# A change to a kernel

A Trainium2 kernel in raw Bass. Each change is traced through the code before it is run; then its result is given, and at the end why.

## The inputs

From the reference program:

~~~python
D_MODEL = 1024
BATCH = 1
SEQ = 256
DEPTH = 2
N_MIXERS = 2
N_LAYERS_A = (DEPTH + 1) // 2
N_LAYERS_B = DEPTH // 2
A_HEADS = 4
A_QK_DIM = D_MODEL // (2 * A_HEADS)
A_V_DIM = D_MODEL // A_HEADS
A_CHUNK = 128
A_HQ = A_HEADS * A_QK_DIM
A_HV = A_HEADS * A_V_DIM
A_IN_COLS = 2 * A_HQ + 2 * A_HV + 2 * A_HEADS
B_HEADS = 8
B_HEAD_DIM = D_MODEL // (2 * B_HEADS)
B_V_DIM = 2 * B_HEAD_DIM
B_ROT_DIM = B_HEAD_DIM // 4
ROPE_THETA = 500000.0
Q_BLOCK = 128
B_IN_COLS = 3 * D_MODEL
N_EXPERTS = 16
N_GROUPS = 4
EXPERTS_PER_GROUP = N_EXPERTS // N_GROUPS
TOP_K = 2
D_EXPERT = 512
MOE_BLOCK = 128
EPS = 1e-6
RW_HEADS = 8
RW_HEAD = 64
RW_DIM = RW_HEADS * RW_HEAD
RW_LORA_W = 64
RW_LORA_A = 64
RW_LORA_G = 128
RW_SPLITS = [RW_DIM, 2 * RW_DIM, 3 * RW_DIM, 3 * RW_DIM + RW_LORA_W,
             3 * RW_DIM + RW_LORA_W + RW_LORA_A]
SG_GROUPS = 4
SG_CHUNK = 128
SG_GROUP_DIM = 128
SG_DIM = SG_GROUPS * SG_GROUP_DIM
AB_IN_DIM = AB_SHIFT_DIM + 2 * SG_DIM
MLA_HEADS = 16
def setup_inputs(seed=0):
    out = dict(first_inputs(seed))
    for name, value in second_inputs(seed + 1).items():
        if name != "x":
            out[name + "_2"] = value
    return out
def setup_inputs(seed=0):
    import zlib
    import numpy as np
    out = dict(_drawn_inputs(seed))
    spreads = {}
    factors = {'a_h_norm': 3.146,
     'b_q_norm': 5.425,
     'b_k_norm': 7.773,
     'b_lam_k1': 2.699,
     'b_lam_k2': 3.351,
     'b_o_norm': 3.678,
     'rw_w2_2': 8.0,
     'rw_a0_2': 2.877,
     'rw_k_k_2': 8.0,
     'rw_k_a_2': 4.887,
     'rw_gn_g_2': 8.0,
     'rw_gn_b_2': 7.707,
     'sg_ln_g_2': 8.0,
     'sg_ln_b_2': 8.0,
     'sg_b_2': 2.749,
     'mla_q_norm_2': 8.0,
     'mla_kv_norm_2': 8.0,
     'moe_b_group_2': 8.0,
     'moe_b_expert_2': 8.0}
    for name, (base, spread) in spreads.items():
        noise = np.random.default_rng([zlib.crc32(name.encode()), seed]).standard_normal(out[name].shape)
        drawn = base * np.exp(spread * noise) if base else spread * noise
        out[name] = jnp.asarray(drawn.astype(out[name].dtype))
    for name, factor in factors.items():
        out[name] = (out[name] * factor).astype(out[name].dtype)
    return out
~~~

## The kernel

This version passes the check below. Parts that the changes do not touch are left out, as marked.

~~~python
from contextlib import ExitStack, contextmanager
import math
import numpy as np
import concourse.bass as bass
from concourse import mybir
F32 = mybir.dt.float32
I32 = mybir.dt.int32
ALU = mybir.AluOpType
ACT = mybir.ActivationFunctionType
AX_X = mybir.AxisListType.X
P = 128
D = 1024
KT = D // P
S = 256
TT = S // P
RING = 6
# ... lines 17 to 29 left out
CAP = 64
NARROW = 32
FIXED = 2
MAXLEFT = 14
def shape_constants():
# ... lines 35 to 59 left out
    sel = np.zeros((P, 4 * P))
# ... lines 61 to 76 left out
    names, at, parts = {}, 0, []
# ... lines 78 to 108 left out
def stage(nc, tag, names):
    names = names.split()
    with ExitStack() as held:
        sems = [held.enter_context(nc.semaphore(f"{tag}_{n}", num=STAGE_SEM0 + i)) for i, n in enumerate(names)]
        with nc.Block() as block:
            yield (block, *sems)
        nc.all_engine_barrier(sems_to_clear=range(STAGE_SEM0, STAGE_SEM0 + len(names)))
def linker(eng, sem):
    count = [0]
    def link(ins):
        count[0] += 1
        ins.then_inc(sem, 1)
        eng.wait_ge(sem, count[0])
    return link
def marker(eng, sem):
    count = [0]
# ... lines 125 to 133 left out
class Chip:
    def __init__(self, nc, t, ctx, cnames):
        self.nc, self.t = nc, t
        def sb(name, shape, dt=F32):
            return ctx.enter_context(nc.sbuf_tensor(name, shape, dt))
        self.ring = sb("ring", [P, RING, SLOT])
        self.X = sb("X", [P, KT, S])
        self.H = sb("H", [P, KT, S])
        self.big = sb("scratch", [P, NBUF * BUF])
        self.B = [self.big[:, i * BUF:(i + 1) * BUF] for i in range(NBUF)]
        self.PS = ctx.enter_context(nc.psum_tensor("PS", [P, 8, BANK], F32))
        self.vec = sb("vec", [P, NVEC])
        self.mod = sb("mod", [P, 96])
        self.small = sb("small", [P, 64])
        self.route = sb("route", [P, 136 + S])
        self.later_in = ctx.enter_context(nc.semaphore("later_in"))
        self.later = 0
        self.left = sb("left", [1, 64], I32)
        self.act_rows = sb("act_rows", [P, 512])
        self.ada_win = sb("ada_windows", [P, KT, 63])
        self.ada_ones = sb("ada_ones", [P, 63])
        self.ident = sb("ident", [P, P])
        self.ones = sb("ones", [P, P])
        self.ones64 = sb("ones64", [P, P])
        self.consts = t["consts"]
        self.cnames = cnames
        self.slot_loaded = [ctx.enter_context(nc.semaphore(f"slot_loaded{i}")) for i in range(RING)]
        self.slot_free = [ctx.enter_context(nc.semaphore(f"slot_free{i}")) for i in range(RING)]
        self.plan = []
        self.used = 0
        self.spare_loaded = [ctx.enter_context(nc.semaphore(f"spare_loaded{i}")) for i in range(3)]
        self.spare_plan = []
        self.dynamic = set()
        self.pending = []
        self.spare_used = 0
    def v(self, name, j=0, w=1):
        at, _ = VCOL[name]
        return self.vec[:, at + j:at + j + w]
    def const(self, name):
        at, w = self.cnames[name]
        return self.consts[:, at:at + w]
    def row(self, name, j=0, w=None):
        at, ww = RCOL[name]
        w = ww if w is None else w
        return self.t["rows"][0:1, at + j:at + j + w].to_broadcast([P, w])
    def unit(self, u):
        _, a, b = self.plan[u].shape
        return self.ring[:, u % RING, 0:a * b].rearrange("p (a b) -> p a b", b=b)
# ... lines 182 to 192 left out
        x, at = self.spare_plan[self.spare_used][i]
# ... lines 194 to 199 left out
    def catch_up(self, sp, most=RING):
# ... lines 201 to 209 left out
    out, at = [], 0
# ... lines 211 to 216 left out
def project(C, tag, tiles, units, evict, on="act", nb=4, loads=(), late={}, late_evict=None,
            vector=None, vector_end=None, scalar_at={}, tensor_at={}, tensor_end=None, vector_at={}):
    nc = C.nc
    u0 = C.used
# ... lines 221 to 224 left out
    with stage(nc, tag, "chain summed evicted late_evicted aside reply landed") as (
# ... lines 226 to 240 left out
        def _(pe):
            seen = -1
            for i, (u, pairs, M, N) in enumerate(tiles):
# ... lines 244 to 252 left out
                for k, (lhsT, rhs) in enumerate(pairs):
                    sides = lhsT if isinstance(lhsT, list) else [lhsT]
# ... lines 255 to 296 left out
def cm_tiles(C, u, x, cols=None, m=P, kt=KT, at=0):
# ... lines 298 to 301 left out
def tm_tiles(C, u, x, kt=KT, cols=slice(None)):
# ... lines 303 to 305 left out
def norm(C, tag, src, groups, per, mat, n, eps, sq, out, post=None, affine=None, center=None, floor=None,
# ... lines 307 to 309 left out
    src, sq = v(src), v(sq)
# ... lines 311 to 423 left out
class Router:
    def __init__(self, outputs, groups):
        self.outputs, self.groups = outputs, groups
# ... lines 427 to 434 left out
def modulated_norm(C, tag, gain, shift, scale, loads=(), before=None, ahead=(), router=None):
# ... lines 436 to 443 left out
def layer_norm(C, tag, src, g, b, loads=(), before=None, ahead=(), router=None):
# ... lines 445 to 447 left out
def ada_unit(C, pe, at, u, last_u=23):
# ... lines 449 to 460 left out
        last = C.nc.vector.tensor_scalar(acc, w[:, k, :], c, None, ALU.mult) if k == 0 else \
# ... lines 462 to 467 left out
        last = C.nc.tensor.matmul(C.PS[:, bank, at + j:at + j + 1], fold[:, j * P:(j + 1) * P], C.ones[:, 0:1],
                                  start=True, stop=True)
# ... lines 470 to 474 left out
def begin(C):
# ... lines 476 to 479 left out
    first = [(C.vec[:, :], t["vec"]), (C.ident[:, :], C.const("ident")), (C.ones[:, :], C.const("ones"))]
# ... lines 481 to 567 left out
class Filler:
    def __init__(self, C, tiles, slots):
        self.C, self.tiles, self.slots = C, tiles, slots
        self.at = self.slot = self.seen = 0
    def place(self, t):
        return self.C.PS[:, FILL_BANKS[t % 2], 0:S]
    def fill(self, pe, made, taken):
        self.slot += 1
        upto = KT * len(self.tiles) * self.slot // self.slots
        while self.at < upto:
            t, k = divmod(self.at, KT)
            u, pairs, _ = self.tiles[t]
# ... lines 580 to 599 left out
def attention(C, tag, items, scale, causal, maps, scores, values, combine, buf, mask, fill=()):
# ... lines 601 to 604 left out
    E = [buf[:, i * W:(i + 1) * W].rearrange("p (m k) -> p m k", m=maps) for i in range(4)]
    at = 4 * W
# ... lines 607 to 611 left out
    first = ((0, 1) if fill else (0, 1, 6, 7), (0, 6))[maps - 1]
    ahead = len(first)
    bank = lambda i, w0, w1: C.PS[:, first[i % ahead]:first[i % ahead] + maps, w0:w1]
    filler = Filler(C, fill, 3 * n)
    units = sorted({u for u, _, _ in fill})
    with stage(nc, tag, "chain scored limit expd probs transposed probs_T pv_done out fill_made fill_taken") as (
# ... lines 618 to 623 left out
        def _(pe):
# ... lines 625 to 627 left out
            for i in range(n + 4):
                if i < n:
# ... lines 630 to 632 left out
                    for m in range(maps):
                        pairs = scores(h, m, qb, nks[i])
# ... lines 635 to 649 left out
                if i >= 4:
# ... lines 651 to 655 left out
                    for x in range(len(values(h, 0))):
                        for b in range(nks[j]):
                            vv, M, col = values(h, b)[x]
# ... lines 659 to 701 left out
        def _(act):
            warm(C, ACT.Exp)
            for i in range(n + 4):
# ... lines 705 to 711 left out
                if i >= 4:
# ... lines 713 to 715 left out
                    _, M, _ = values(h, 0)[0]
# ... lines 717 to 739 left out
def mlstm(C):
# ... lines 741 to 746 left out
    sel = misc[:, 64:64 + 512].rearrange("p (h m) -> p h m", h=4)
# ... lines 748 to 752 left out
    at = [i for i, x in enumerate(ML_UNITS) if x == "w"]
# ... lines 754 to 771 left out
        for n, at in enumerate(fold_at):
# ... lines 773 to 838 left out
    with stage(nc, "ml_mix", names) as (block, chain, bcast, scored, lowered, expd, weighted, summed, abs_den, divided, gated,
# ... lines 840 to 871 left out
        def _(act):
# ... lines 873 to 882 left out
            def square(h):
# ... lines 884 to 944 left out
def diff_attention(C):
# ... lines 946 to 955 left out
    at = [i for i, x in enumerate(DA_UNITS) if x == "w"]
# ... lines 957 to 964 left out
        a, tt = divmod(i - 16, 2)
# ... lines 966 to 995 left out
    for n, (X, gain) in enumerate(((Q, C.v("b_q_norm")), (K_, C.v("b_k_norm")))):
# ... lines 997 to 999 left out
    wide = lambda x: x.unsqueeze(1).to_broadcast([P, 2, S])
    with ExitStack() as held:
        squared, square_sum, logged, root, normed, scaled, turned, roped, folded, added_up = (
            held.enter_context(nc.semaphore(f"da_{n}")) for n in (
                "squared", "square_sum", "logged", "root", "normed", "scaled", "turned", "roped", "folded", "added_up"))
        def square(c):
# ... lines 1006 to 1078 left out
    at = [i for i, x in enumerate(DA_OUT_UNITS) if x == "w"]
# ... lines 1080 to 1102 left out
def mla(C):
# ... lines 1104 to 1118 left out
    u0 = C.used
# ... lines 1120 to 1144 left out
    both = tiles3(C.B[5], 0, 4)
# ... lines 1146 to 1160 left out
        g, tt = divmod(i - 24, 2)
# ... lines 1162 to 1177 left out
    u0 = C.used
# ... lines 1179 to 1192 left out
def cross_attention(C, tag, src, gain, bias, made=False):
    nc = C.nc
    Q, O = tiles3(C.B[1]), tiles3(C.B[4])
    M, K_, V = (C.H[:, :, :], tiles3(C.B[8]), C.B[5]) if made else (tiles3(C.B[5]), tiles3(C.B[2]), C.B[3])
# ... lines 1197 to 1208 left out
        a, tt = divmod(i - first_q + 4, 2)
        return nc.scalar.copy(V[:, tt, a * 512:(a + 1) * 512], ps)
    cen, sq, r = tiles3(C.B[6]), tiles3(C.B[7]), C.B[9][:, 0:S]
    means, squares = C.PS[:, 4, 0:S], C.PS[:, 5, 0:S]
    with ExitStack() as held:
        mean_sum, centered, squared, square_sum, logged, root, scaled, normed = (
            held.enter_context(nc.semaphore(f"{tag}_ln_{n}")) for n in (
# ... lines 1216 to 1263 left out
class Moe:
    def __init__(self, C, E):
        self.E, self.cap = E, CAP
        self.wide = 4 if E == 16 else 3
        self.htok = C.B[6].rearrange("p (t d) -> p t d", t=TT)
        self.yacc = tiles3(C.B[7])
        b = C.big[:, 8 * BUF:10 * BUF]
        self.xg = b[:, 0:1024].rearrange("p (k c) -> p k c", k=KT)
        self.yg = b[:, 1024:2048]
        self.gT = b[:, 2048:2048 + S]
        self.gT_next = b[:, 3840:3840 + S]
        self.pick = b[:, 2304:2560].rearrange("p (t c) -> p t c", t=TT)
        self.sil = b[:, 2560:3072]
        self.actT = b[:, 3072:3584].rearrange("p (f c) -> p f c", f=4)
        self.actT_narrow = b[:, 3072:3328].rearrange("p (f c) -> p f c", f=4)
        self.pick_w = b[:, 3584:3840].rearrange("p (t c) -> p t c", t=TT)
        self.act = C.act_rows[:, :]
        w = E + 2
        self.rank = C.route[:, 0:2 * w].rearrange("p (t e) -> p t e", t=TT)
        self.gate = C.route[:, 2 * w:4 * w].rearrange("p (t e) -> p t e", t=TT)
        self.iota = C.route[:, 136:136 + S]
        self.left = C.left[0:1, 0:32]
        self.order = C.left[0:1, 32:32 + E - FIXED]
        self.list_row = C.H[:, :, :].rearrange("p k t -> p (k t)")[0:1, :]
        self.count = self.list_row[:, 544:544 + E]
# ... lines 1289 to 1294 stand in the diff
    link(nc.vector.scalar_tensor_tensor(tmp, tmp, -1000.0, iota1.unsqueeze(1).to_broadcast(shape), ALU.mult, ALU.add))
    link(nc.vector.tensor_reduce(at, tmp, AX_X, ALU.min))
    link(nc.vector.tensor_tensor(hot, tmp, at.unsqueeze(2).to_broadcast(shape), ALU.is_equal))
# ... lines 1298 to 1304 left out
def moe1_loads(C):
    return route_loads(C, Moe(C, 16), [(0, C.t["w_router"])], lambda br: [(br, C.row("router_bias"))], ROUTER1)
def moe2_loads(C, l):
    t = C.t
# ... lines 1309 to 1316 stand in the diff
    router = ROUTER2 if hier else ROUTER1
    NL = router.outputs
    br = router.bias(C)
    lt = C.B[8][:, 1456:1456 + P]
# ... lines 1321 to 1323 left out
        at = o[0]
# ... lines 1325 to 1327 left out
    tmp, h1, h2, mk, sel, gs = take(E), take(E), take(E), take(E), take(E), take(E)
    pair = take(24)
    gtmp, ghot = take(G), take(G)
    mx, s1, s2, s3 = (take(1).rearrange("p t n -> p (t n)") for _ in range(4))
    assert o[0] <= 1536
# ... lines 1333 to 1344 stand in the diff
                last = nc.tensor.matmul(C.PS[:, tt, 0:NL], router.sums(C)[:, tt * P:(tt + 1) * P], router.group_sum(C)[:, 0:NL],
                                        start=True, stop=True)
            last.then_inc(logits, 1)
# ... lines 1348 to 1351 left out
            last.then_inc(logits, 1)
            for k in range(WARM):
                nc.tensor.matmul(C.PS[:, 2, 0:S], C.ones[:, :], X[:, k, :], start=True, stop=True)
            pe.wait_ge(chosen, 1)
            nc.tensor.matmul(C.PS[:, 2, 0:E], lt, sel[:, 0, :], start=True, stop=True)
# ... lines 1357 to 1367 stand in the diff
                if k % 4 == 3:
                    last.then_inc(gathered, 1)
            pe.wait_ge(weighed, 1)
            for tt in range(TT):
                last = nc.tensor.transpose(C.PS[:, 3, tt * P:(tt + 1) * P], M.pick_w[:, tt, :], C.ident[:, :])
            last.then_inc(gathered, 1)
        @block.scalar
        def _(act):
            act.wait_ge(logits, 1)
            lps = C.PS[:, 0:2, 0:NL]
            if hier:
                nc.scalar.copy(lg, lps).then_inc(sig, 1)
            else:
                nc.scalar.activation(lg, lps, ACT.Sigmoid).then_inc(sig, 1)
            act.wait_ge(logits, 2)
            for tt in range(TT):
                nc.scalar.copy(M.htok[:, tt, :].rearrange("p (k j a) -> p j a k", k=KT, j=KT),
                               C.PS[:, 4 + 2 * tt:6 + 2 * tt, :].rearrange("p b (j a k) -> p (b j) a k", j=4, k=KT)).then_inc(tokens, 1)
# ... lines 1386 to 1391 stand in the diff
            act.wait_ge(gathered, 3)
            nc.scalar.copy(M.gT_next, C.PS[:, 3, 0:S])
        @block.vector
# ... lines 1395 to 1400 stand in the diff
                gsc, esc = sc[:, :, 0:G], sc[:, :, G:NL]
            else:
                esc = sc
# ... lines 1404 to 1422 left out
            dve.sem_inc(chosen, 1)
            nc.vector.memset(M.gate[:, :, E:E + 2], 0.0)
            nc.vector.memset(M.rank[:, :, E:E + 2], -1.0)
            if hier:
# ... lines 1427 to 1429 left out
                dve.sem_inc(ex, 1)
# ... lines 1431 to 1434 left out
            dve.wait_ge(ranks, 1)
            rank, gate = M.rank[:, :, 0:E], M.gate[:, :, 0:E]
# ... lines 1437 to 1439 left out
            first = lambda x: x[:, :, 0:FIXED].unsqueeze(3).to_broadcast([P, TT, FIXED, CAP])
            by_expert = lambda x: x.rearrange("p t (x c) -> p t x c", c=CAP)
            slots = M.iota[:, 0:CAP].unsqueeze(1).unsqueeze(1).to_broadcast([P, TT, FIXED, CAP])
# ... lines 1443 to 1448 stand in the diff
                e2 = ghot_in[:, 8:10]
                link(nc.vector.tensor_reduce(s1, ghot_in[:, 0:8].rearrange("p (t g) -> p t g", t=TT), AX_X, ALU.add))
                link(nc.vector.tensor_scalar(s2, e2, 1.0, None, ALU.add))
# ... lines 1452 to 1455 left out
                link(nc.vector.tensor_tensor(tmp, h2, s2.unsqueeze(2).to_broadcast(sh), ALU.mult))
                link(nc.vector.tensor_tensor(gate, gate, tmp, ALU.add))
            else:
# ... lines 1459 to 1485 stand in the diff
    o1 = lambda i: M.list_row[:, i * 96:i * 96 + n]
    live, before, key, one, first = (o1(i) for i in range(5))
    square = M.list_row[:, 660:660 + MAXLEFT * n // 2].rearrange("o (i j) -> o i j", j=n)
# ... lines 1489 to 1499 left out
    inner = lambda x: x.unsqueeze(1).to_broadcast([1, m, n])
    for part in range(2):
        place = M.iota[0:1, part * m + 1:part * m + m + 1].unsqueeze(2).to_broadcast([1, m, n])
# ... lines 1503 to 1507 left out
def build_pick(nc, M, es, wide, done):
    n = CAP if wide else NARROW
    for tt in range(TT):
        for x in range(2):
            col = bass.ds(es[x], 1)
            c = slice(n * x, n * x + n)
            nc.vector.tensor_scalar(M.pick[:, tt, c], M.iota[:, 0:n], M.rank[:, tt, col], None, ALU.is_equal)
            if wide:
                last = nc.vector.tensor_scalar(M.pick_w[:, tt, c], M.iota[:, 0:n], M.rank[:, tt, col], M.gate[:, tt, col],
                                               ALU.is_equal, ALU.mult)
            else:
                last = nc.vector.tensor_scalar(M.pick_w[:, tt, :].rearrange("p (h c) -> p h c", h=2)[:, :, c],
                                               M.iota[:, 0:n].unsqueeze(1).to_broadcast([P, 2, n]),
                                               M.rank[:, tt, col], M.gate[:, tt, col], ALU.is_equal, ALU.mult)
    last.then_inc(done, 1)
def gather(C, M, w, done, rows=None):
    nc = C.nc
    rows = rows or w
    for k in range(KT):
        for tt in range(TT):
            nc.tensor.matmul(C.PS[:, k // 4, (k % 4) * P:(k % 4) * P + w], M.htok[:, tt, k * P:(k + 1) * P],
                             M.pick[:, tt, 0:w], start=(tt == 0), stop=(tt == 1))
    for tt in range(TT):
        last = nc.tensor.transpose(C.PS[0:rows, 3, tt * P:(tt + 1) * P], M.pick_w[:, tt, 0:rows], C.ident[:, :])
    last.then_inc(done, 1)
def take_gathered(C, M, w, done, rows=None):
    nc = C.nc
    rows = rows or w
    for g in range(2):
        nc.scalar.copy(M.xg[:, 4 * g:4 * g + 4, 0:w], C.PS[:, g, :].rearrange("p (k c) -> p k c", c=P)[:, :, 0:w])
    nc.scalar.copy(M.gT_next[0:rows, :], C.PS[0:rows, 3, 0:S]).then_inc(done, 1)
def row_product(C, x, ws, bank, col=slice(None), ks=None):
# ... lines 1540 to 1547 left out
def gather_narrow(C, M, done):
    nc = C.nc
    for k in range(KT):
        for tt in range(TT):
            nc.tensor.matmul(C.PS[:, 0, 64 * k:64 * k + 64], M.htok[:, tt, k * P:(k + 1) * P], M.pick[:, tt, 0:64],
                             start=(tt == 0), stop=(tt == 1))
    for tt in range(TT):
        last = nc.tensor.transpose(C.PS[:, 1, tt * P:(tt + 1) * P], M.pick_w[:, tt, :], C.ident[:, :])
    last.then_inc(done, 1)
def take_narrow(C, M, done):
    nc = C.nc
    nc.scalar.copy(M.xg[:, :, 0:64], C.PS[:, 0, :].rearrange("p (k c) -> p k c", c=64))
    nc.scalar.copy(M.gT_next, C.PS[:, 1, 0:S]).then_inc(done, 1)
# ... lines 1561 to 1602 left out
        last = nc.tensor.transpose(C.PS[:, bank, f * P:f * P + w], M.act[0:w, f * P:(f + 1) * P], C.ident[0:w, 0:w])
# ... lines 1604 to 1608 left out
        last = nc.tensor.matmul(C.PS[:, bank, j * S:(j + 1) * S], M.yg[0:w, d * P:(d + 1) * P], gT[0:w, :],
                                start=True, stop=True)
    return last
def accumulate(C, M, q, bank, done):
    nc = C.nc
    y = M.yacc[:, 2 * q:2 * q + 2, :].rearrange("p j t -> p (j t)")
    nc.vector.tensor_tensor(y, y, C.PS[:, bank, :], ALU.add).then_inc(done, 1)
# ... lines 1616 to 1630 stand in the diff
        def blocks(eng, body):
            eng.wait_ge(listed, 1)
            count = eng.value_load(M.left[0:1, 0:1], min_val=0, max_val=MAXLEFT)
            with eng.If(count > 0):
# ... lines 1635 to 1638 left out
        def pair_experts(eng, at, top):
            return [eng.value_load(M.order[0:1, bass.ds(at + x, 1)], min_val=0, max_val=top) for x in range(2)]
        def main_pairs(eng, body, listing=None):
# ... lines 1642 to 1646 left out
            if listing:
                listing()
            body(None, WIDE, True, True, False)
            body(None, WIDE + 1, False, True, False)
# ... lines 1651 to 1657 stand in the diff
            return n is None and base == 0
        def place(n, base, j):
            return u0 + j if opening(n, base) else u0 + 3 + j
        def weights(n, base, j):
            return C.spare(j - 3) if opening(n, base) and j > 2 else C.unit(place(n, base, j))
        def free(eng, n, base, j):
            if not opening(n, base) or j < 3:
# ... lines 1665 to 1679 stand in the diff
                parts = [(dst, src(e)) for dst, src in left]
                sp.wait_ge(left_down_done, n + 1)
                for (dst, src), landed in zip(parts, (left_gate_in, left_up_in, left_down_in)):
                    sp.dma_start(dst, src).then_inc(landed, 16)
# ... lines 1684 to 1688 left out
        def _(pe):
            def scatter(n, base, wide):
                pe.wait_ge(y_taken, times(n, base, 2, 2))
                pe.wait_ge(added, times(n, base, 4, 1))
# ... lines 1693 to 1695 left out
                for q in range(4):
                    if q == 3:
                        pe.wait_ge(added, times(n, base, 4, 2))
                    scatter_quarter(C, M, q, P, SB[q], M.gT).then_inc(scattered, 1)
            def pair(n, base, wide, wide_before, wide_after):
# ... lines 1701 to 1711 left out
                first, second, down = [[weights(n, base, j + x) for x in range(2)] for j in (0, 2, 4)]
                gate, up = slice(0, 512), slice(512, 1024)
# ... lines 1714 to 1738 left out
                if wide:
                    turn_act(C, M, P, 4).then_inc(act_turned, 1)
                else:
                    for b in range(2):
                        last = nc.tensor.transpose(C.PS[:, 4, b * P:(b + 1) * P], M.act[:, b * P:(b + 1) * P], C.ident[:, :])
                    last.then_inc(act_turned, 1)
                if wide_after is not None:
                    pe.wait_ge(picked, times(n, base, 1, 2))
# ... lines 1747 to 1750 left out
                pe.wait_ge(actT_ready, times(n, base, 1, 1))
                pe.wait_ge(added, times(n, base, 4, 4 if wide else 3))
                arrived(4)
                if wide:
                    for half in range(2):
                        row_product(C, M.actT, down, 5 + half, slice(half * 512, (half + 1) * 512)).then_inc(down_done, 1)
                else:
                    narrow_down(C, M, down, 5).then_inc(down_done, 2)
            pe.sem_inc(left_down_done, 1)
            pe.sem_inc(scattered, 4)
            pe.sem_inc(gathered, 1)
            main_pairs(pe, pair)
            scatter(None, pairs - 1, False)
# ... lines 1764 to 1777 stand in the diff
                for t in range(2):
                    last = nc.tensor.transpose(C.PS[:, 4, t * P:(t + 1) * P], M.act[:, t * P:(t + 1) * P], C.ident[:, :])
                last.then_inc(left_act_turned, 1)
                pe.wait_ge(left_actT_ready, n + 1)
                pe.wait_ge(left_down_in, n * 16 + 16)
                for f in range(4):
                    for s in range(2):
                        last = nc.tensor.matmul(C.PS[sides[s], 5, :], M.actT[:, f, 0:64], M.ow_down[:, f, s * 512:(s + 1) * 512],
                                                start=(f == 0), stop=(f == 3))
                last.then_inc(left_down_done, 1)
# ... lines 1788 to 1799 stand in the diff
        def _(act):
            def pair(n, base, wide, wide_before, wide_after):
                act.wait_ge(first_done if halves else gate_done, times(n, base, 1, 1))
                for j in range(2):
                    free(act, n, base, j)
                if halves:
                    act.wait_ge(gate_done, times(n, base, 1, 1))
                w = 512 if wide else S
                nc.scalar.activation(M.sil[:, 0:w], C.PS[:, 2, 0:w], ACT.Silu).then_inc(silu_done, 1)
                act.wait_ge(act_turned, times(n, base, 1, 1))
                if wide:
                    nc.scalar.copy(M.actT, C.PS[:, 4, :].rearrange("p (f c) -> p f c", c=P)).then_inc(actT_ready, 1)
                else:
# ... lines 1813 to 1817 left out
                    last.then_inc(actT_ready, 1)
                if wide_after is None:
                    act.wait_ge(scattered, times(n, base, 4, 4))
                else:
                    act.wait_ge(gathered, times(n, base, 1, 2))
                nc.scalar.copy(M.gT, M.gT_next).then_inc(gT_moved, 1)
                act.wait_ge(gT_moved, times(n, base, 1, 1))
# ... lines 1825 to 1828 left out
                if wide:
                    for half in range(2):
                        act.wait_ge(down_done, times(n, base, 2, half + 1))
# ... lines 1832 to 1834 left out
                        nc.scalar.copy(M.yg[:, half * 512:(half + 1) * 512], C.PS[:, 5 + half, :]).then_inc(y_taken, 1)
                else:
                    act.wait_ge(down_done, times(n, base, 2, 2))
                    for j in range(4, 6):
                        free(act, n, base, j)
                    nc.scalar.copy(M.yg[:, 0:512], C.PS[:, 5, :]).then_inc(y_taken, 2)
            act.sem_inc(y_taken, 2)
            act.sem_inc(taken, 1)
            warm(C, ACT.Silu)
# ... lines 1844 to 1850 stand in the diff
                nc.scalar.copy(M.actT.rearrange("p (s t) c -> p s t c", s=2)[:, :, :, 0:64],
                               C.PS[:, 4, 0:S].rearrange("p (t s c) -> p s t c", t=2, s=2)).then_inc(left_actT_ready, 1)
                act.wait_ge(left_down_done, n + 2)
# ... lines 1854 to 1861 stand in the diff
            link = linker(dve, chain)
            def pair(n, base, wide, wide_before, wide_after):
                if wide_after is not None:
                    es = pair_experts(dve, times(n, base, 2, 0), E - 1)
                    dve.wait_ge(gathered, times(n, base, 1, 1))
                    build_pick(nc, M, es, wide_after, picked)
                dve.wait_ge(silu_done, times(n, base, 1, 1))
                dve.wait_ge(up_done, times(n, base, 1, 1))
                for j in range(2, 4):
                    free(dve, n, base, j)
                if wide:
                    nc.vector.tensor_tensor(act_columns(M, slice(0, P)), hidden(M.sil), hidden(C.PS[:, 3, :]),
                                            ALU.mult).then_inc(act_ready, 1)
                else:
                    nc.vector.tensor_tensor(M.act[:, 0:S].rearrange("s (f p) -> s p f", f=4), hidden(M.sil[:, 0:S]),
                                            hidden(C.PS[:, 3, 0:S]), ALU.mult).then_inc(act_ready, 1)
                if wide_before is not None:
                    add(n, base, wide_before)
            def add(n, base, wide):
                for q in range(4):
                    dve.wait_ge(scattered, times(n, base, 4, q + 1))
                    if wide:
                        accumulate(C, M, q, SB[q], added)
# ... lines 1885 to 1892 stand in the diff
                list_left(C, M, link)
                dve.sem_inc(listed, 1)
# ... lines 1895 to 1921 stand in the diff
    C.spare_used += 1
def by_rows(w):
    return w.rearrange("e (p k) n -> e p k n", p=P)
# ... lines 1925 to 1927 left out
    return by_rows(t["moe_w_gu"][l]), by_rows(t["moe_w_down"][l])
def moe2_rows(t, l):
    return tuple(by_rows(t[n][l]) for n in ("moe_w_gate_2", "moe_w_up_2", "moe_w_down_2"))
# ... lines 1931 to 1939 stand in the diff
    experts(C, tag + "e", M, src, True, left, both[:, :, 0:512], both[:, :, 512:1024])
    def close(k):
        return C.nc.vector.scalar_tensor_tensor(C.X[:, k, :], M.yacc[:, k, :], C.mod[:, 48 * l + 40 + k:48 * l + 41 + k],
                                                C.X[:, k, :], ALU.mult, ALU.add)
    return close
# ... lines 1945 to 1953 stand in the diff
    T = M.yacc
    def close(k):
        return C.nc.vector.scalar_tensor_tensor(T[:, k, :], C.X[:, k, :], ALPHA, T[:, k, :], ALU.mult, ALU.add)
# ... lines 1957 to 1967 left out
def mixer_ab(C, close):
    nc = C.nc
    B = C.B
# ... lines 1971 to 2021 left out
        both = lambda x: x.unsqueeze(1).to_broadcast([P, TT, 512])
# ... lines 2023 to 2036 left out
        g, tt = divmod(i - first_mix, 2)
# ... lines 2038 to 2060 left out
    K2, E = half(B[6], 0), half(B[6], 1)
# ... lines 2062 to 2149 left out
    def bank(b):
        return C.PS[:, b, :].rearrange("p (h c) -> p h c", c=P)
    names = ("chain product ut um ot w_begun nt mb mk squared taken applied grown turned x0_ready solved_a solved_d finished")
    with stage(nc, "rw_tri", names) as (block, chain, product, ut, um, ot, w_begun, nt, mb, mk, squared, taken, applied, grown,
# ... lines 2154 to 2156 left out
        def _(pe):
            def products(tb, b, lhs, rhs):
                tc = slice(tb * P, (tb + 1) * P)
                for j in range(4):
                    for g in range(2):
                        rw, pair = rows[4 * g + j]
# ... lines 2163 to 2303 left out
    unit = Hf[:, 0:64]
# ... lines 2305 to 2460 left out
        C = Chip(nc, t, ctx, cnames)
        C.plan, C.spare_plan, C.dynamic = weight_plan(t)
# ... lines 2463 to 2536 left out
~~~

## The check

Each version is built for the chip and then run in the instruction-level simulator with its race detector on. The run must end, and the outputs must be finite and agree with the reference within bounds. A version can fail by a data race, a semaphore race, a deadlock, NaN or inf, wrong values, a read of memory that it has not written, or a refusal by the build. The simulator fills memory that was never written with NaN and refuses most reads of bytes that still belong to an earlier tile.

## Change 1, to the kernel above

~~~diff
--- before.py
+++ after.py
@@ -1289,6 +1289,14 @@
         self.slots = self.list_row[:, 760:760 + E]
         self.ow_gu = C.big[:, 0:8192]
         self.ow_down = C.big[:, 8192:12288].rearrange("p (k n) -> p k n", k=4)
+class Leftover:
+    def __init__(self, C, M):
+        h = C.H[:, :, :].rearrange("p k t -> p (k t)")
+        self.htok = M.htok
+        self.pick = h[:, 0:128].rearrange("p (t c) -> p t c", t=TT)
+        self.pick_w = h[:, 128:384].rearrange("p (t c) -> p t c", t=TT)
+        self.gT_next = h[:, 384:640]
+        self.xg = h[:, 640:1152].rearrange("p (k c) -> p k c", k=KT)
 def pick_first(nc, link, v, iota1, hot, tmp, top, at, shape):
     link(nc.vector.tensor_reduce(top, v, AX_X, ALU.max))
     link(nc.vector.tensor_tensor(tmp, v, top.unsqueeze(2).to_broadcast(shape), ALU.is_equal))
@@ -1309,8 +1317,8 @@
     return route_loads(C, Moe(C, 32), [(0, t["moe_w_group_2"][l]), (4, t["moe_w_expert_2"][l])],
                        lambda br: [(br[:, 0:4], C.row("moe_b_group_2", 4 * l, 4)),
                                    (br[:, 4:36], C.row("moe_b_expert_2", 32 * l, 32))], ROUTER2)
-WARM = 6
-def route(C, tag, M, X, hier, ahead):
+WARM, EARLY = 6, RING - 3
+def route(C, tag, M, X, hier, ahead, sources):
     nc = C.nc
     E, G = M.E, 4
     per = E // G
@@ -1333,12 +1341,22 @@
     iota1 = C.small[:, 32:32 + E]
     ghot_in = b[:, 0:12]
     sh, gsh = [P, TT, E], [P, TT, G]
-    with stage(nc, tag, "chain logits sig chosen ranks ex tokens picked weighed gathered") as (
-            block, chain, logits, sig, chosen, ranks, ex, tokens, picked, weighed, gathered):
+    n, u0 = E - FIXED, C.used
+    table = lambda at, w: C.B[9][0:E, at:at + w]
+    falls = C.B[9][:, 32:64]
+    place, more, hits, rank_of, number = table(64, n), table(96, E), table(128, n), table(160, 1), table(161, 1)
+    with stage(nc, tag, "chain logits sig chosen ranks ex tokens picked weighed gathered ranked placed ordered") as (
+            block, chain, logits, sig, chosen, ranks, ex, tokens, picked, weighed, gathered, ranked, placed, ordered):
         @block.sync
         def _(sp):
             for i in ahead:
                 C.load_spare(sp, i)
+            sp.wait_ge(ordered, 1)
+            es = [sp.value_load(M.order[0:1, x:x + 1], min_val=0, max_val=E - 1) for x in range(2)]
+            for j in range(EARLY):
+                v = u0 + 3 + j
+                sp.wait_ge(C.slot_free[v % RING], v // RING)
+                sp.dma_start(C.unit(v), sources[j // 2](es[j % 2])).then_inc(C.slot_loaded[v % RING], 16)
         @block.tensor
         def _(pe):
             for tt in range(TT):
@@ -1357,11 +1375,20 @@
             nc.tensor.matmul(C.PS[:, 2, 64:64 + E], lt, sel[:, 1, :], start=True, stop=False)
             nc.tensor.matmul(C.PS[:, 2, 64:64 + E], C.ones[:, :], sel[:, 0, :], start=False, stop=True).then_inc(ranks, 1)
             for tt in range(TT):
-                last = nc.tensor.matmul(C.PS[:, 3, 0:E], C.ones[:, :], sel[:, tt, :], start=(tt == 0), stop=(tt == 1))
-            last.then_inc(ranks, 1)
+                nc.tensor.matmul(C.PS[:, 3, 0:E], C.ones[:, :], sel[:, tt, :], start=(tt == 0), stop=(tt == 1))
+            for tt in range(TT):
+                nc.tensor.matmul(C.PS[0:E, 3, 64:64 + E], C.ones[:, 0:E], sel[:, tt, :], start=(tt == 0), stop=False)
+            nc.tensor.matmul(C.PS[0:E, 3, 64:64 + E], falls[:, 0:E], lt[:, 0:E], start=False, stop=True)
+            for tt in range(TT):
+                nc.tensor.matmul(C.PS[0:E, 3, 128:129], sel[:, tt, :], C.ones[:, 0:1], start=(tt == 0), stop=False)
+            nc.tensor.matmul(C.PS[0:E, 3, 128:129], lt[:, 0:E], falls[:, 0:1], start=False, stop=True).then_inc(ranks, 1)
             pe.wait_ge(tokens, TT)
             pe.wait_ge(picked, 1)
             for k in range(KT):
+                if k == 2:
+                    pe.wait_ge(ranked, 1)
+                    nc.tensor.matmul(C.PS[0:1, 2, 256:256 + n], number, hits, start=True, stop=True)
+                    nc.tensor.matmul(C.PS[0:1, 2, 320:320 + E], rank_of, C.ident[0:E, 0:E], start=True, stop=True).then_inc(placed, 1)
                 for tt in range(TT):
                     last = nc.tensor.matmul(C.PS[:, k // 4, (k % 4) * P:(k % 4 + 1) * P], M.htok[:, tt, k * P:(k + 1) * P],
                                             M.pick[:, tt, :], start=(tt == 0), stop=(tt == 1))
@@ -1386,6 +1413,8 @@
             if hier:
                 act.wait_ge(ex, 1)
                 nc.scalar.activation(ghot_in[:, 0:10], ghot_in[:, 0:10], ACT.Exp).then_inc(sig, 1)
+            act.wait_ge(placed, 1)
+            nc.scalar.copy(M.order, C.PS[0:1, 2, 256:256 + n]).then_inc(ordered, 1)
             for g in range(2):
                 act.wait_ge(gathered, g + 1)
                 nc.scalar.copy(M.xg[:, 4 * g:4 * g + 4, :], C.PS[:, g, :].rearrange("p (k c) -> p k c", c=P))
@@ -1395,6 +1424,13 @@
         def _(dve):
             link = linker(dve, chain)
             link(nc.vector.tensor_scalar(iota1, M.iota[:, 0:E], 1001.0, None, ALU.add))
+            link(nc.vector.memset(falls, -1.0 / 64))
+            link(nc.vector.memset(falls[0:FIXED], -1000.0))
+            link(nc.vector.memset(falls[0:FIXED - 1], -1.0 / 64))
+            link(nc.vector.tensor_copy(place, M.iota[0:E, 0:n]))
+            link(nc.vector.tensor_scalar(place[:, 0:2], M.iota[0:E, 0:2], float(n), None, ALU.add))
+            link(nc.vector.tensor_reduce(number, lt[0:E, 0:E], AX_X, ALU.add))
+            link(nc.vector.tensor_scalar(number, number, -1.0, float(E - 1), ALU.mult, ALU.add))
             dve.wait_ge(sig, 1)
             link(nc.vector.tensor_tensor(sc, lg, br.unsqueeze(1).to_broadcast([P, TT, NL]), ALU.add))
             if hier:
@@ -1443,6 +1479,11 @@
             link(nc.vector.tensor_tensor(by_expert(M.pick), slots, first(M.rank), ALU.is_equal))
             dve.sem_inc(picked, 1)
             dve.wait_ge(ranks, 2)
+            link(nc.vector.tensor_copy(rank_of, C.PS[0:E, 3, 128:129]))
+            link(nc.vector.tensor_scalar(more, C.PS[0:E, 3, 64:64 + E], rank_of, None, ALU.is_gt))
+            link(nc.vector.tensor_reduce(rank_of, more, AX_X, ALU.add))
+            link(nc.vector.tensor_scalar(hits, place, rank_of, None, ALU.is_equal))
+            dve.sem_inc(ranked, 1)
             nc.vector.tensor_copy(M.count, C.PS[0:1, 3, 0:E])
             if hier:
                 dve.wait_ge(sig, 2)
@@ -1459,27 +1500,9 @@
                 link(nc.vector.tensor_tensor(gate, tmp, s1.unsqueeze(2).to_broadcast(sh), ALU.mult))
             link(nc.vector.tensor_tensor(by_expert(M.pick_w), by_expert(M.pick), first(M.gate), ALU.mult))
             dve.sem_inc(weighed, 1)
-def order_experts(C, M, link):
-    nc, E = C.nc, M.E
-    n = E - FIXED
-    row = lambda at, w: M.list_row[:, at:at + w]
-    key, rank, order, at, square = row(600, E), row(640, n), row(680, n), row(720, n), row(800, n * n)
-    sq = square.rearrange("o (i j) -> o i j", i=n)
-    inner = lambda x: x.unsqueeze(1).to_broadcast([1, n, n])
-    outer = lambda x: x.unsqueeze(2).to_broadcast([1, n, n])
-    iota = M.iota[0:1, :]
-    nc.vector.memset(M.slots[:, 0:FIXED], float(CAP))
-    link(nc.vector.scalar_tensor_tensor(key, M.count, 64.0, iota[:, 0:E], ALU.mult, ALU.subtract))
-    link(nc.vector.tensor_tensor(sq, inner(key[:, FIXED:E]), outer(key[:, FIXED:E]), ALU.is_gt))
-    link(nc.vector.tensor_reduce(rank, sq, AX_X, ALU.add))
-    link(nc.vector.tensor_scalar(at, rank, n - 2.5, float(-n), ALU.is_gt, ALU.mult))
-    link(nc.vector.scalar_tensor_tensor(at, rank, 2.0, at, ALU.add, ALU.add))
-    link(nc.vector.tensor_tensor(sq, inner(at), outer(iota[:, 0:n]), ALU.is_equal))
-    link(nc.vector.tensor_tensor(sq, sq, inner(iota[:, FIXED:E]), ALU.mult))
-    link(nc.vector.tensor_reduce(order, sq, AX_X, ALU.add))
-    link(nc.vector.tensor_copy(M.order, order))
-    link(nc.vector.tensor_scalar(M.slots[:, FIXED:E], rank, 2 * M.wide - FIXED - 0.5, float(CAP - NARROW), ALU.is_lt, ALU.mult))
-    link(nc.vector.tensor_scalar(M.slots[:, FIXED:E], M.slots[:, FIXED:E], float(NARROW), None, ALU.add))
+            dve.wait_ge(placed, 1)
+            link(nc.vector.tensor_scalar(M.slots, C.PS[0:1, 2, 320:320 + E], 2 * M.wide - 0.5, float(CAP - NARROW), ALU.is_lt, ALU.mult))
+            link(nc.vector.tensor_scalar(M.slots, M.slots, float(NARROW), None, ALU.add))
 def list_left(C, M, link):
     nc, E = C.nc, M.E
     n = 3 * E
@@ -1616,15 +1639,16 @@
 def experts(C, tag, M, sources, halves, left, left_gate, left_up):
     nc = C.nc
     E, u0, WIDE = M.E, C.used, M.wide
+    L = Leftover(C, M)
     pairs = E // 2
     ringed = 6 * pairs - 3
     SB = (7, 5, 6, 7)
-    names = "picked gathered taken first_done gate_done up_done silu_done act_ready act_turned actT_ready down_done y_taken scattered added gT_moved chain ordered listed"
+    names = "picked gathered taken first_done gate_done up_done silu_done act_ready act_turned actT_ready down_done y_taken scattered added gT_moved chain listed"
     names += " left_gate_in left_up_in left_down_in left_picked left_gathered left_taken left_gate_done left_silu_done left_act_ready"
     names += " left_act_turned left_actT_ready left_down_done left_y_taken left_scattered left_added"
     sides = [slice(0, 64), slice(64, 128)]
     with stage(nc, tag, names) as (block, picked, gathered, taken, first_done, gate_done, up_done, silu_done, act_ready, act_turned,
-                                   actT_ready, down_done, y_taken, scattered, added, gT_moved, chain, ordered, listed,
+                                   actT_ready, down_done, y_taken, scattered, added, gT_moved, chain, listed,
                                    left_gate_in, left_up_in, left_down_in, left_picked, left_gathered, left_taken, left_gate_done,
                                    left_silu_done, left_act_ready, left_act_turned, left_actT_ready, left_down_done, left_y_taken,
                                    left_scattered, left_added):
@@ -1651,7 +1675,7 @@
             if pairs - 2 > WIDE + 2:
                 with eng.Fori(0, pairs - WIDE - 4) as n:
                     body(n, WIDE + 2, False, False, False)
-            body(None, pairs - 2, False, False, None)
+            body(None, pairs - 2, False, False, False)
         def times(n, base, k, add):
             return k * base + add if n is None else n * k + (k * base + add)
         def opening(n, base):
@@ -1665,15 +1689,15 @@
                 eng.sem_inc(C.freed(place(n, base, j)), 1)
         @block.sync
         def _(sp):
-            def pair(i):
+            def pair(i, first=0):
                 es = pair_experts(sp, 2 * i, E - 1)
-                for j in range(6):
+                for j in range(first, 6):
                     v = u0 + 3 + j
                     src = sources[j // 2](es[j % 2])
                     sp.wait_ge(C.slot_free[v % RING], i + v // RING)
                     sp.dma_start(C.unit(v), src).then_inc(C.slot_loaded[v % RING], 16)
-            sp.wait_ge(ordered, 1)
-            with sp.Fori(0, pairs - 2) as i:
+            pair(0, EARLY)
+            with sp.Fori(1, pairs - 2) as i:
                 pair(i)
             def left_over(n):
                 e = entry(sp, 1, n, E - 1)
@@ -1764,14 +1788,15 @@
             def left_over(n):
                 pe.wait_ge(left_added, n + 1)
                 pe.wait_ge(left_picked, n + 1)
-                gather(C, M, 64, left_gathered, P)
+                pe.wait_ge(taken, pairs)
+                gather(C, L, 64, left_gathered, P)
                 pe.wait_ge(left_taken, n + 1)
                 pe.wait_ge(left_gate_in, n * 16 + 16)
                 pe.wait_ge(left_up_in, n * 16 + 16)
                 for bank, w in ((2, left_gate), (3, left_up)):
                     for k in range(KT):
                         for s in range(2):
-                            last = nc.tensor.matmul(C.PS[sides[s], bank, 0:S], M.xg[:, k, 0:64], w[:, k, s * S:(s + 1) * S],
+                            last = nc.tensor.matmul(C.PS[sides[s], bank, 0:S], L.xg[:, k, :], w[:, k, s * S:(s + 1) * S],
                                                     start=(k == 0), stop=(k == KT - 1))
                     last.then_inc(left_gate_done, 1)
                 pe.wait_ge(left_act_ready, n + 1)
@@ -1788,12 +1813,10 @@
                 pe.wait_ge(left_y_taken, n + 1)
                 for d in range(4):
                     for s in range(2):
-                        last = nc.tensor.matmul(C.PS[:, 2 * s + d // 2, (d % 2) * S:(d % 2 + 1) * S],
-                                                M.yg[sides[s], d * P:(d + 1) * P], M.gT_next[sides[s], :], start=True, stop=True)
+                        last = nc.tensor.matmul(C.PS[:, 6 * s + d // 2, (d % 2) * S:(d % 2 + 1) * S],
+                                                M.yg[sides[s], d * P:(d + 1) * P], L.gT_next[sides[s], :], start=True, stop=True)
                 last.then_inc(left_scattered, 1)
             blocks(pe, left_over)
-            pe.wait_ge(picked, pairs)
-            gather_narrow(C, M, gathered)
             pair(None, pairs - 1, False, None, None)
             scatter(None, pairs, False)
         @block.scalar
@@ -1844,7 +1867,7 @@
             main_pairs(act, pair)
             def left_over(n):
                 act.wait_ge(left_gathered, n + 1)
-                take_gathered(C, M, 64, left_taken, P)
+                take_gathered(C, L, 64, left_taken, P)
                 act.wait_ge(left_gate_done, 2 * n + 1)
                 nc.scalar.activation(M.sil[:, 0:S], C.PS[:, 2, 0:S], ACT.Silu).then_inc(left_silu_done, 1)
                 act.wait_ge(left_act_turned, n + 1)
@@ -1854,8 +1877,6 @@
                 nc.scalar.copy(M.yg[:, 0:512], C.PS[:, 5, :]).then_inc(left_y_taken, 1)
             act.wait_ge(scattered, 4 * pairs)
             blocks(act, left_over)
-            act.wait_ge(gathered, pairs)
-            take_narrow(C, M, taken)
             pair(None, pairs - 1, False, None, None)
         @block.vector
         def _(dve):
@@ -1885,8 +1906,6 @@
                     else:
                         accumulate_narrow(C, M, q, added)
             dve.sem_inc(picked, 1)
-            order_experts(C, M, link)
-            dve.sem_inc(ordered, 1)
             dve.sem_inc(added, 4)
             nc.vector.memset(M.yacc, 0.0).then_inc(added, 1)
             def listing():
@@ -1895,27 +1914,27 @@
             main_pairs(dve, pair, listing)
             add(None, pairs - 1, False)
             dve.wait_ge(added, 4 * pairs + 1)
-            dve.wait_ge(gathered, pairs - 1)
             dve.sem_inc(left_added, 1)
             def left_over(n):
                 e, first = entry(dve, 1, n, E - 1), entry(dve, 1 + MAXLEFT, n, S - 64)
                 for tt in range(TT):
                     col = bass.ds(e, 1)
                     want = M.iota[:, bass.ds(first, 64)]
-                    nc.vector.tensor_scalar(M.pick[:, tt, 0:64], want, M.rank[:, tt, col], None, ALU.is_equal)
+                    nc.vector.tensor_scalar(L.pick[:, tt, :], want, M.rank[:, tt, col], None, ALU.is_equal)
                     for s in range(2):
-                        last = nc.vector.tensor_scalar(M.pick_w[:, tt, sides[s]], want, M.rank[:, tt, col], M.gate[:, tt, col],
+                        last = nc.vector.tensor_scalar(L.pick_w[:, tt, sides[s]], want, M.rank[:, tt, col], M.gate[:, tt, col],
                                                        ALU.is_equal, ALU.mult)
                 last.then_inc(left_picked, 1)
                 dve.wait_ge(left_silu_done, n + 1)
                 dve.wait_ge(left_gate_done, 2 * n + 2)
                 nc.vector.tensor_tensor(M.act[:, 0:S], M.sil[:, 0:S], C.PS[:, 3, 0:S], ALU.mult).then_inc(left_act_ready, 1)
                 dve.wait_ge(left_scattered, n + 1)
-                y = M.yacc.rearrange("p j t -> p (j t)")
-                nc.vector.tensor_tensor(y, y, C.PS[:, 0:4, :].rearrange("p b n -> p (b n)"), ALU.add).then_inc(left_added, 1)
+                for s in range(2):
+                    y = M.yacc[:, 4 * s:4 * s + 4, :].rearrange("p j t -> p (j t)")
+                    last = nc.vector.tensor_tensor(y, y, C.PS[:, 6 * s:6 * s + 2, :].rearrange("p b n -> p (b n)"), ALU.add)
+                last.then_inc(left_added, 1)
                 dve.wait_ge(left_added, n + 2)
             blocks(dve, left_over)
-            build_pick(nc, M, pair_experts(dve, 2 * (pairs - 2), E - 1), False, picked)
             pair(None, pairs - 1, False, None, None)
             add(None, pairs, False)
     C.used += ringed
@@ -1931,9 +1950,9 @@
 def moe1(C, tag, l):
     t = C.t
     M = Moe(C, 16)
-    route(C, tag + "r", M, C.H, False, (2,))
     gu, dn = moe1_rows(t, l)
     src = (lambda e: gu[e, :, 0:4, :], lambda e: gu[e, :, 4:8, :], lambda e: dn[e])
+    route(C, tag + "r", M, C.H, False, (2,), src)
     both = M.ow_gu.rearrange("p (k n) -> p k n", k=KT)
     down = by_blocks(t["moe_w_down"][l])
     left = [(both[:, 0:4, :], src[0]), (both[:, 4:8, :], src[1]), (M.ow_down, lambda e: down[e])]
@@ -1945,9 +1964,9 @@
 def moe2(C, tag, l):
     t = C.t
     M = Moe(C, 32)
-    route(C, tag + "r", M, C.X, True, (1, 2))
     g, u, d = moe2_rows(t, l)
     src = (lambda e: g[e], lambda e: u[e], lambda e: d[e])
+    route(C, tag + "r", M, C.X, True, (1, 2), src)
     gate, up = (M.ow_gu[:, i * 4096:(i + 1) * 4096].rearrange("p (k n) -> p k n", k=KT) for i in range(2))
     down = by_blocks(t["moe_w_down_2"][l])
     experts(C, tag + "e", M, src, False, [(gate, src[0]), (up, src[1]), (M.ow_down, lambda e: down[e])], gate, up)
~~~

### Trace

1. Hunks in order.
- `Leftover`: new views in `C.H`: pick 0:128, pick_w 128:384, gT_next 384:640, xg 640:1152.
- `route`: argument `sources`, `EARLY = 3`, tables in `C.B[9]` columns 32:162, semaphores ranked, placed, ordered. Sync loads three ring units.
- PE: two more groups in bank 3 (64:64+E and 128), two matmuls in bank 2 (256 and 320).
- ACT copies `M.order` from bank 2. DVE fills the tables, ranks the experts and writes `M.slots`.
- `order_experts` is removed.
- `experts`: `ordered` is gone, pair `pairs - 2` gets `wide_after` False, sync does `pair(0, EARLY)` then `Fori(1, pairs - 2)`.
- Leftover gather uses `L`, its scatter uses banks 0,1,6,7, and the late gather, take and build_pick are removed.
- `moe1`, `moe2`: row sources are made before `route`.

2. Do the new tables overlap one another or live data? `falls` 32:64, `place` 64:94 at E=32, `more` 96:128, `hits` 128:158, `rank_of` 160, `number` 161. They are disjoint. `C.B[9]` starts at column 2048 of `M`'s `b`, so all lie in `M.gT` (2048:2304), first written in `experts`. `M.pick` begins at column 256 of `B[9]`. The start of the router scratch `b` is left out. `ghot_in = b[:, 0:12]` does not reach column 32 even if `b` is `B[9]`.

3. Are the sort keys right? `falls` ends as row 0 = -1/64, row 1 = -1000, other rows -1/64. With lt strictly triangular (lt[p,j]=1 for p<j), column sums are 0 for j=0, -1/64 for j=1, and about -1000 - (j-1)/64 from j=2. `number` = E-1 - (E-1-p) = p, which fits the same lt. The contents of lt are left out. Bank 3 columns 64+j hold count_j + fall_j on every row, and column 128 holds count_i + fall_i. All values are exact multiples of 1/64 below 2048, so an expert never beats itself. Ranks 0 and 1 go to the fixed experts, since the others are at most about -744.

4. Is the order the old one? `place` = [n, n+1, 2, ..., n-1]. Overall rank R is old rank r + 2. The old code put r = n-2 and n-1 at positions 0 and 1 and r at r+2 otherwise; the new code puts R=n at 0, R=n+1 at 1 and R at R. They are equal. Slots: R < 2*wide-0.5 equals r < 2*wide-2-0.5, and fixed experts get 64. Equal.

5. PSUM groups. In bank 3 the three groups follow one another on PE, each with `start=True` on its first matmul. A later start clears bits of finished groups only, not data, as the Trainium skill's PSUM page says. In bank 2 the rank columns were read by DVE before `ranked`, on which PE waits, so writing 256 and 320 is ordered after those reads. Operands: K=E rows from partition 0, outputs [1,n] and [1,E]; legal.

6. Do two engines meet in bank 2? ACT waits `placed` and runs `nc.scalar.copy(M.order, C.PS[0:1, 2, 256:256 + n])`. DVE waits `placed` and reads `C.PS[0:1, 2, 320:320 + E]`. No semaphore orders one against the other, and both are quadrant 0. The Trainium skill's PSUM page counts read against read on one bank and quadrant as a collision when simultaneous. In time, DVE after `ranked` still runs the count copy, the gate arithmetic and the `pick_w` product, each linked, before this read, while ACT is waiting for `placed` already. The overlap is unlikely, yet not excluded by a semaphore. Columns are disjoint and neither is a write. This stays a possible finding.

7. Waits in `route`. PE at k=2 needs `ranked`; DVE needs `ranks` 2, already issued by PE. ACT needs `placed` before its `gathered` copies; PE does not wait on those copies before that. For hier, `sig` 2 comes before ACT's `placed` wait. DVE's `placed` comes after `weighed`, so PE's last transposes are free. No cycle. `falls` is linked before `chosen`, which PE waits on, so it is written before PE reads it. lt is read before `sig`; its load is in left-out lines, and no load wait stands in the printed route code.

8. Early loads. u0 is the same `C.used` in both functions, as nothing printed in `route` advances it. Units u0+3, +4, +5 avoid the slots of the opening units u0..u0+2, and the wait `v // RING` is the i=0 value of the old one. The pieces are source 0 of es0, source 0 of es1, source 1 of es0; `pair(0, 3)` adds the other three. Increments per slot are unchanged: each unit of i=0 is loaded once. `M.order` is written by ACT and `ordered` precedes the value load.

9. `H` as holder. In moe1 X is `C.H`; PE's last reads of X (WARM matmuls) precede its wait on `chosen`, and slots are written after `placed`. Nothing printed in `experts` writes `H` between the count and slots writes and `list_left`. `list_left` reads them on DVE, and its links cover those reads before `listed`; L's first write follows on the same DVE, and ACT's writes follow `left_gathered`.

10. Pair `pairs - 2` with `wide_after` False. For E=16, pairs=8, base 6: DVE loads order 12 and 13 (n=14, the last two), waits `gathered` 7, raises `picked` to 8; PE waits 6+2=8 and gathers, `gathered` 8; ACT waits 8, moves gT, takes, and `taken` becomes 8. PE's new `wait_ge(taken, pairs)` is met. The last pair's xg and gT_next now survive the leftover trips because those use `L`. For E=32 the counts are 15, 16, 16 likewise.

11. Leftover banks. Gather writes 0,1,3 and `left_taken` frees 0 and 1 before the scatter. Banks 6 and 7 were drained by DVE: `added` reaches 4*pairs+1 before `left_added`. s=0 gives banks 0,1 and yacc blocks 0:4; s=1 gives 6,7 and 4:8, matching columns d*P of each side. On the next trip PE waits `left_added` n+1. After the last trip, the final scatter into bank 7 follows PE's wait on `act_ready` of pair pairs-1, whose DVE product comes after the accumulation and `dve.wait_ge(left_added, n + 2)`. Closed.

12. Removed waits. `gathered` pairs-1 guarded `M.pick`, which leftovers no longer write. ACT's gT move for the last pair waits `scattered` 4*pairs, supplied by `scatter(None, pairs - 1)` before the blocks. No wait for the old `ordered` remains in the printed experts code.

13. Weighing: the sort, counts and buffers agree. What is left is the unordered pair of bank 2 reads of step 6, possible only if reads alone count or they overlap. The riskiest new access otherwise is leftover data in `H` beside the list row, closed by `dve.sem_inc(listed, 1)` after the linked `list_left`. A pass is expected, with a bank conflict as the main alternative.

Verdict before the run: it passes the check (chance of passing: 77 in 100).

### Result

The version failed with a data race.

~~~text
PsumBankConflict: PSUM bank conflict (core 0): Activation READ(PS) and the earlier DVE READ(PS) both use PSUM bank 2, partitions 0-31, and nothing orders them: the earlier instruction is DVE instruction #227 and engine Activation is only synchronized with DVE instructions through #223.
Prior Instruction I-1517 : DVE TensorScalarPtr wait:S[moe1_0r_placed]>=1 out=[dt.float32@H_set+760:[[2048, 1], [1, 16]]] in=[dt.float32@PS_set+1344:[[4096, 1], [1, 16]], 7.5, 32] op0=AluOpType.is_lt reverse0=False op1=AluOpType.mult reverse1=False apply_transpose=False is_tensor_scalar_addr=False is_scalar_tensor_tensor=False is_tensor_tensor_scan=False negate_second_output=False  update:S[moe1_0r_chain]++1
Current Instruction I-1409 : ACT TensorCopy wait:S[moe1_0r_placed]>=1 out=[dt.int32@left_set+32:[[64, 1], [1, 14]]] in=[dt.float32@PS_set+1280:[[4096, 1], [1, 14]]]  update:S[moe1_0r_ordered]++1
~~~

## Trying a fix

Step 6 found this: PS_set+1280 is bank 2 column 256, read by ACT for `M.order`; +1344 is column 320, read by DVE for `M.slots`. Both wait only for `placed`. A repair can order the reads; DVE waiting for `ordered` does so without delaying the order copy behind `weighed`.

~~~diff
--- before.py
+++ after.py
@@ -1502,4 +1502,5 @@
             dve.sem_inc(weighed, 1)
             dve.wait_ge(placed, 1)
+            dve.wait_ge(ordered, 1)
             link(nc.vector.tensor_scalar(M.slots, C.PS[0:1, 2, 320:320 + E], 2 * M.wide - 0.5, float(CAP - NARROW), ALU.is_lt, ALU.mult))
             link(nc.vector.tensor_scalar(M.slots, M.slots, float(NARROW), None, ALU.add))
~~~

`ordered` rises when the ACT copy completes, so the DVE read of bank 2 starts after it, in both routers. ACT's copy depends on `placed`, which needs `ranked`, raised earlier on DVE, and in the hierarchical case on `ex`; none needs the slots, so no cycle arises. Sync reads the same count without lowering it. The remaining risk is a second fault that this stop hid, in the early loads, the leftover buffers in `H` or the left-out table contents. Chance of passing: 85 in 100.

The patched version passed the check.

The run confirms that `dve.wait_ge(ordered, 1)` closes the reported conflict and that no second fault stops this check; the patched version was not run on a chip. The patch cures the fault and gives up only the freedom of the two bank 2 reads to overlap. The kept `dve.wait_ge(placed, 1)` is redundant, since ACT's copy waits for `placed` itself. No other printed place needs mending.

## Why change 1 failed

The deciding rule is in the Trainium skill's PSUM page and in the message: two engines must not access one bank and quadrant at once, reads against reads included, and disjoint columns do not help. Before the change `order_experts` computed both `M.order` and `M.slots` on DVE from `M.list_row`, so neither engine read them from PSUM.

On a chip the two reads, if they coincide, can return wrong values with status 1004, by the same page; whether they coincide was not run. The run shows the missing order, not the overlap.

The trace in hindsight. Step 6 found the very pair and cited the rule, then set it aside: "The overlap is unlikely, yet not excluded by a semaphore. Columns are disjoint and neither is a write." None of these excuses counts: the page's rule covers disjoint columns and reads alike. The check asks for an order, not for likelihood. The timing was also assumed: ACT and DVE both stop at `placed`, so if DVE arrives before PE's increment they can start together. Step 6 is also wrong to call the count copy linked: `nc.vector.tensor_copy(M.count, C.PS[0:1, 3, 0:E])` stands without `link`.

Step 13 then repeats the slip, "possible only if reads alone count or they overlap", although step 6 had already said that reads count. Step 6 had already listed the waits before the two bank 2 reads, `act.wait_ge(placed, 1)` and `dve.wait_ge(placed, 1)`; taking the missing order between the reads as a fault would have decided the forecast.

Steps 7 and 11, on the waits in `route` and the leftover banks, hold in the patched version too. Step 5 says that DVE had read the rank columns before `ranked`; those reads stand in left-out lines.

To carry over. When two engines access one PSUM bank and quadrant, look for a chain of waits that starts one access only after the other has completed. Without it, forecast a bank conflict, even for two reads of disjoint columns that seem far apart in time.
